# A change to a kernel

A Trainium2 kernel in Tile for eight cores. Each change is traced through the code before it is run; then its result is given, and at the end why.

## The inputs

From the reference program:

~~~python
D_MODEL = 2048
BATCH = 1
SEQ = 512
DEPTH = 1
N_MIXERS = 4
D_FF = 4 * D_MODEL
EPS = 1e-6
NEG = -1e30
FORCE = 1e30
CONV_WIDTH = 31
NSA_HEADS = 16
NSA_HEAD_DIM = D_MODEL // NSA_HEADS
NSA_KV_GROUPS = 4
NSA_HPG = NSA_HEADS // NSA_KV_GROUPS
CMP_BLOCK = 32
CMP_STRIDE = 16
SEL_BLOCK = 64
SEL_TOPK = 16
WINDOW = 512
NSA_Q_CHUNK = 32
POOL_WINDOWS = (2, 4, 8, 16)
POOL_GROUPS = len(POOL_WINDOWS)
POOL_GROUP_DIM = D_MODEL // POOL_GROUPS
MLA_HEADS = 16
MLA_NOPE_DIM = 128
MLA_ROPE_DIM = 64
MLA_V_DIM = 128
MLA_Q_RANK = 512
MLA_KV_RANK = 256
ROPE_THETA = 10000.0
MLA_Q_CHUNK = 128
N_USES = tuple((DEPTH - m + N_MIXERS - 1) // N_MIXERS for m in range(N_MIXERS))
kernel_name = "hybrid_conv_nsa_pool_mla_trunk"
~~~

The reference program's inputs, by name, type and shape, before any split over the cores:

~~~text
x: bfloat16 [1, 512, 2048]
c: bfloat16 [1, 2048]
ada_w: bfloat16 [1, 2048, 12288]
ada_b: bfloat16 [1, 12288]
norm1_g: bfloat16 [1, 2048]
norm2_g: bfloat16 [1, 2048]
mlp_w1: bfloat16 [1, 2048, 8192]
mlp_w2: bfloat16 [1, 8192, 2048]
final_g: bfloat16 [2048]
conv_w_in: bfloat16 [1, 2048, 4096]
conv_b_in: bfloat16 [1, 4096]
conv_w_dw: bfloat16 [1, 31, 2048]
conv_b_dw: bfloat16 [1, 2048]
conv_ln_g: bfloat16 [1, 2048]
conv_ln_b: bfloat16 [1, 2048]
conv_w_out: bfloat16 [1, 2048, 2048]
conv_b_out: bfloat16 [1, 2048]
nsa_w_q: bfloat16 [0, 2048, 2048]
nsa_w_kv_cmp: bfloat16 [0, 2048, 1024]
nsa_w_kv_slc: bfloat16 [0, 2048, 1024]
nsa_w_kv_win: bfloat16 [0, 2048, 1024]
nsa_cmp_pe: bfloat16 [0, 2, 32, 128]
nsa_cmp_w1: bfloat16 [0, 2, 32, 128, 128]
nsa_cmp_w2: bfloat16 [0, 2, 128, 128]
nsa_w_gate: bfloat16 [0, 2048, 48]
nsa_b_gate: bfloat16 [0, 48]
nsa_w_o: bfloat16 [0, 2048, 2048]
pool_w: bfloat16 [0, 4, 512, 512]
pool_b: bfloat16 [0, 2048]
pool_scale: bfloat16 [0, 2048]
mla_w_dq: bfloat16 [0, 2048, 512]
mla_q_norm_g: bfloat16 [0, 512]
mla_w_uq: bfloat16 [0, 512, 3072]
mla_w_dkv: bfloat16 [0, 2048, 320]
mla_kv_norm_g: bfloat16 [0, 256]
mla_w_uk: bfloat16 [0, 256, 2048]
mla_w_uv: bfloat16 [0, 256, 2048]
mla_w_o: bfloat16 [0, 2048, 2048]
~~~

## The kernel

This version passes the check below.

~~~python
import numpy as np
from ml_dtypes import bfloat16 as BF_NP
import concourse.bass as bass
import concourse.tile as tile
from concourse import mybir
CORES = ("core_a", "core_b", "hbm")
BF = mybir.dt.bfloat16
F32 = mybir.dt.float32
AF = mybir.ActivationFunctionType
OP = mybir.AluOpType
AX = mybir.AxisListType
E = mybir.EngineType
T = 512
TC = 256
NCH = T // TC
EPS = 1e-6
XW = 32 + T + 4
def input_shard_spec():
    s = {}
    s["c"] = (None, CORES)
    s["ada_w"] = (None, CORES, None)
    s["norm2_g"] = (None, CORES)
    s["mlp_w1"] = (None, None, CORES)
    s["mlp_w2"] = (None, CORES, None)
    s["final_g"] = (CORES,)
    s["conv_w_dw"] = (None, None, CORES)
    s["conv_b_dw"] = (None, CORES)
    s["conv_ln_g"] = (None, CORES)
    s["conv_ln_b"] = (None, CORES)
    s["conv_w_out"] = (None, None, CORES)
    s["conv_b_out"] = (None, CORES)
    return s
def _table():
    t = np.zeros((128, 192), BF_NP)
    t[:, :128] = np.eye(128)
    for p in range(128):
        t[p, 128 + p % 32] = 1.0
    for j in range(4):
        for m in range(8):
            k = 30 - 4 * m - j
            if k >= 0:
                t[k, 160 + j * 8 + m] = 0.5
    return t
def kernel(tc, ins, outs):
    nc = tc.nc
    out = outs[0]
    x = ins["x"][0]
    sp, act, pool, dve, pe = nc.sync, nc.scalar, nc.gpsimd, nc.vector, nc.tensor
    from contextlib import ExitStack
    es = ExitStack()
    with es:
        sb = es.enter_context(tc.sbuf_pool(name="sb", bufs=1))
        wk = es.enter_context(tc.sbuf_pool(name="wk", bufs=2))
        ps = es.enter_context(tc.psum_pool(name="ps", bufs=4))
        pt = es.enter_context(tc.psum_pool(name="pt", bufs=2))
        es.enter_context(tc.manual_schedule(engines={E.PE, E.Pool, E.SP, E.DVE, E.Activation}))
        def after(later, *earlier):
            for e in earlier:
                tc.add_manual_dep(later.ins, e.ins.name, mybir.DependencyInfo(
                    mybir.DependencyClass.Sync, mybir.DependencyReason.DATA), reason="order of the DMA queues")
        r_ada = sb.tile([128, 2, 8, 16], F32, name="r_ada")
        r_own = sb.tile([128, 8, 6], F32, name="r_own")
        r_g2 = sb.tile([128, 8, 2], F32, name="r_g2")
        r_ln = [sb.tile([128, 8, 4], F32, name=f"r_ln{c}") for c in range(NCH)]
        r_rms = [sb.tile([128, 8, 2], F32, name=f"r_rms{c}") for c in range(NCH)]
        r_vy = [sb.tile([128, 8, 2 * TC], BF, name=f"r_vy{c}") for c in range(NCH)]
        r_zf = [sb.tile([128, 8, 520], BF, name=f"r_zf{c}") for c in range(NCH)]
        shared = [r_ada[:], r_own[:], r_g2[:]] + [t[:] for g in (r_ln, r_rms, r_vy, r_zf) for t in g]
        cc = es.enter_context(tc.collective(replica_groups=[list(range(8))], shared_outs=shared, sems=25))
        sems = iter(cc.sems)
        def gather(dst, src):
            sem = next(sems)
            n = cc.remote_dma_broadcast_einops(dst, src, remote_sem=sem, repeat="R p f -> S p R f")
            cc.wait_inc(sem, n, acquire=[dst])
        def alltoall(dst, src):
            sem = next(sems)
            n = cc.remote_dma_broadcast_einops(dst, src, remote_sem=sem, rearrange="R p S f -> S p R f")
            cc.wait_inc(sem, n, acquire=[dst])
        xall = sb.tile([128, 4, 2048], BF, name="xall", tag="bigA")
        xt = [xall[:, t, :] for t in range(4)]
        ada = ins["ada_w"][0].rearrange("(k p) n -> p k n", p=128)
        adas = {}
        pend = []
        def load(dst, src, gate=None, depth=3):
            ld = sp.dma_start(dst, src)
            if gate is not None:
                after(ld, gate)
            if depth and len(pend) >= depth:
                after(ld, pend[-depth])
            pend.append(ld)
            return ld
        def load_x(t, **kw):
            load(xt[t], x[t * 128:(t + 1) * 128, :], **kw)
        def load_ada(sec, **kw):
            t = sb.tile([128, 2, 2048], BF, name=f"ada{sec}", tag="ada", bufs=3)
            adas[sec] = t
            for k in range(2):
                load(t[:, k, :], ada[:, k, sec * 2048:(sec + 1) * 2048], **kw)
        win = sb.tile([128, 16, 2, 256], BF, name="win", tag="win")
        win_d = ins["conv_w_in"][0].rearrange("(k p) (h n) -> p k h n", p=128, h=2)
        def load_win(k0, k1, **kw):
            for h in range(2):
                load(win[:, k0:k1, h, :], win_d[:, k0:k1, h, bass.ds(pid * 256, 256)], **kw)
        tab = nc.inline_tensor(_table(), name="tab")
        cst = sb.tile([128, 192], BF, name="cst")
        ident = cst[:, 0:128]
        vecc = sb.tile([2, 128], BF, name="vecc")
        vec1 = sb.tile([48, 128], BF, name="vec1")
        wd = sb.tile([31, 256], BF, name="wd")
        vec2 = sb.tile([22, 128], BF, name="vec2")
        row2 = lambda a: a.rearrange("(i p) -> i p", p=128)
        act.dma_start(cst[:], tab[:, :])
        act.dma_start(vecc[:], row2(ins["c"][0]))
        act.preload_act_table(AF.Silu)
        load_ada(1, depth=0)
        load_x(0, depth=0)
        pool.dma_start(vec1[0:16, :], ins["norm1_g"][0].rearrange("(k p) -> k p", p=128))
        pool.dma_start(vec1[16:48, :], ins["ada_b"][0, 0:4096].rearrange("(k p) -> k p", p=128))
        pool.dma_start(wd[:], ins["conv_w_dw"][0])
        pool.dma_start(vec2[0:2, :], row2(ins["norm2_g"][0]))
        pool.dma_start(vec2[6:8, :], row2(ins["conv_b_dw"][0]))
        pool.dma_start(vec2[8:10, :], row2(ins["conv_ln_g"][0]))
        pool.dma_start(vec2[10:12, :], row2(ins["conv_ln_b"][0]))
        pool.dma_start(vec2[12:14, :], row2(ins["conv_b_out"][0]))
        pid = sp.partition_id()
        load_win(0, 2, depth=0)
        ones = sb.tile([128, 1], BF, name="ones")
        dve.memset(ones[:], 1.0 / 2048)
        mhalf = sb.tile([128, 4], F32, name="mhalf")
        dve.memset(mhalf[:], -0.5)
        X = sb.tile([128, 8, XW], BF, name="X", tag="X")
        dve.memset(X[:, :, 0:40], 0.0)
        pc_ = pt.tile([128, 2], BF, name="pc_", tag="sm")
        pe.transpose(pc_[:], vecc[:], cst[0:2, 0:2])
        cs = sb.tile([128, 2], BF, name="cs")
        act.activation(cs[:], pc_[:], AF.Silu)
        p1 = pt.tile([128, 48], BF, name="p1", tag="sm")
        pe.transpose(p1[:], vec1[:], cst[0:48, 0:48])
        v1 = sb.tile([128, 48], F32, name="v1")
        dve.tensor_copy(v1[:], p1[:])
        def ada_cols(dst, sec, first=True):
            for k in range(2):
                for b in range(16):
                    pe.matmul(dst[:, b:b + 1], adas[sec][:, k, b * 128:(b + 1) * 128], cs[:, k:k + 1],
                              start=first and k == 0 and b == 0, stop=k == 1, skip_group_check=True)
        def mod_gather(slot, sec):
            pm = pt.tile([128, 16], F32, name="pm1", tag="sm")
            ada_cols(pm[:], sec)
            t = wk.tile([128, 16], F32, name="s_ada")
            done = dve.tensor_copy(t[:], pm[:])
            gather(r_ada[:, slot, :, :], t[:])
            return done
        def mod_sum(slot, sec):
            m = sb.tile([128, 16], F32, name=f"mod{sec}")
            dve.tensor_reduce(m[:], r_ada[:, slot, :, :].rearrange("p r f -> p f r"), axis=AX.X, op=OP.add)
            dve.tensor_add(m[:], m[:], v1[:, 16 + 16 * sec:32 + 16 * sec])
            return m
        sent = mod_gather(0, 1)
        load_win(2, 4, gate=sent, depth=0)
        load_x(1, depth=0)
        load_win(4, 8, depth=0)
        load_win(8, 12, depth=5)
        load_win(12, 16, depth=5)
        load_ada(0, depth=4)
        load_x(2)
        ssq = sb.tile([128, 4], F32, name="ssq")
        rs1 = sb.tile([128, 4], F32, name="rs1")
        rsb = sb.tile([128, T], F32, name="rsb")
        hT = sb.tile([128, 16, T], BF, name="hT", tag="bigB")
        xoT = sb.tile([128, 2, T], F32, name="xoT")
        a1 = sb.tile([128, 16], F32, name="a1")
        def square_x(t):
            junk = wk.tile([128, 2048], BF, name="junk", tag="o")
            act.activation(junk[:], xt[t], AF.Square, accum_out=ssq[:, t:t + 1])
        def scale_t(dst, pp, k0, n):
            dve.tensor_tensor(dst, pp, a1[:, k0:k0 + n].unsqueeze(2).broadcast_to([128, n, 128]), OP.mult)
        def transpose_x(t, pieces=1, between=None):
            pps = []
            for g in range(2):
                pp = pt.tile([128, 8, 128], BF, name="pp", tag="tp")
                for k in range(8):
                    pe.transpose(pp[:, k, :], xt[t][:, (8 * g + k) * 128:(8 * g + k + 1) * 128], ident)
                pps.append(pp)
            if between:
                between()
            for g in range(2):
                n = 8 // pieces if g == 0 else 8
                for k in range(0, 8, n):
                    scale_t(hT[:, 8 * g + k:8 * g + k + n, t * 128:(t + 1) * 128], pps[g][:, k:k + n, :], 8 * g + k, n)
        def start_scale():
            sc1 = mod_sum(0, 1)
            dve.scalar_tensor_tensor(a1[:], sc1[:], 1.0, v1[:, 0:16], OP.add, OP.mult)
        def row_scale(c):
            ms = wk.tile([128, 2], F32, name="ms")
            dve.tensor_scalar(ms[:], ssq[:, 2 * c:2 * c + 2], 1.0 / 2048, EPS, OP.mult, OP.add)
            pool.tensor_tensor(rs1[:, 2 * c:2 * c + 2], ms[:], mhalf[:, 0:2], OP.pow)
            h = halves(rs1[:, 2 * c:2 * c + 2], 2)
            bc = pt.tile([128, TC], F32, name="bcr", tag="sm")
            for b in range(2):
                bcast(bc[:, b * 128:(b + 1) * 128], h, b)
            act.copy(rsb[:, c * TC:(c + 1) * TC], bc[:])
        def halves(col, n):
            h = wk.tile([128, 2, 4], BF, name="hl")
            dve.tensor_copy(h[:, 0, 0:n], col)
            dve.tensor_sub(h[:, 1, 0:n], col, h[:, 0, 0:n])
            return h
        def bcast(dst, h, b):
            for q in range(2):
                pe.matmul(dst, h[:, q, b:b + 1].broadcast_to([128, 128]), ident, start=q == 0, stop=q == 1)
        wc = sb.tile([128, 64, 32], BF, name="wc")
        def conv_weights():
            pw = pt.tile([128, 64], F32, name="pw", tag="sm")
            for j in range(4):
                for g in range(8):
                    pe.matmul(pw[32 * j:32 * j + 32, 8 * g:8 * g + 8], wd[:, 32 * g:32 * g + 32],
                              cst[0:31, 160 + 8 * j:168 + 8 * j], start=True, stop=True)
            wt = sb.tile([128, 64], F32, name="wt")
            dve.tensor_copy(wt[:], pw[:])
            dve.tensor_tensor(wc[:], cst[:, 128:160].unsqueeze(1).broadcast_to([128, 64, 32]),
                              wt[:].unsqueeze(2).broadcast_to([128, 64, 32]), OP.mult)
        xo = sb.tile([128, 4, 256], BF, name="xo")
        fg = sb.tile([128, 256], BF, name="fg")
        wout = sb.tile([128, 16, 256], BF, name="wout", tag="wout")
        w1 = sb.tile([128, 16, 1024], BF, name="w1")
        w1_d = ins["mlp_w1"][0].rearrange("(k p) n -> p k n", p=128)
        def load_w1(half):
            for q in range(8):
                load(w1[:, 2 * q:2 * q + 2, half * 512:half * 512 + 512],
                     w1_d[:, 2 * q:2 * q + 2, half * 512:half * 512 + 512])
        def w_in_acc():
            return [ps.tile([128, 2, TC], F32, name="acc", tag="mm") for _ in range(2)]
        def w_in(c, acc, ks, b0, b1):
            for k in ks:
                v = hT[:, k, c * TC + b0 * 128:c * TC + b1 * 128]
                for i in range(2):
                    for h in range(2):
                        pe.matmul(acc[i][:, h, b0 * 128:b1 * 128], win[:, k, h, i * 128:i * 128 + 128], v,
                                  start=k == 0 and h == 0 and b0 == 0, stop=k == 15, skip_group_check=True)
        v2 = sb.tile([128, 22], F32, name="v2")
        bin_ = sb.tile([128, 4], F32, name="bin_")
        def c0_bias(sh1):
            s1 = sb.tile([128, 16], BF, name="s1")
            dve.tensor_copy(s1[:], sh1[:])
            pc = pt.tile([128, 4], F32, name="pc", tag="sm")
            for h in range(2):
                for i in range(2):
                    for k in range(16):
                        pe.matmul(pc[:, 2 * h + i:2 * h + i + 1], win[:, k, h, i * 128:i * 128 + 128], s1[:, k:k + 1],
                                  start=k == 0, stop=k == 15)
            dve.tensor_add(bin_[:], pc[:], v2[:, 2:6])
            dve.tensor_scalar_mul(bin_[:, 2:4], bin_[:, 2:4], 0.5)
        def glu_rows(c, acc):
            r = rsb[:, c * TC:(c + 1) * TC]
            gs, vs = [], []
            for i in range(2):
                g = wk.tile([128, TC], F32, name="gg", tag="x1")
                dve.tensor_mul(g[:], acc[i][:, 1, :], r)
                gs.append(g)
                v = wk.tile([128, TC], F32, name="gv", tag="rb")
                dve.tensor_mul(v[:], acc[i][:, 0, :], r)
                vs.append(v)
            return gs, vs
        def glu(c, gs, vs):
            u = wk.tile([128, 2, TC], BF, name="u")
            for i in range(2):
                act.activation(gs[i][:], gs[i][:], AF.Tanh, bias=bin_[:, 2 + i:3 + i], scale=0.5)
                act.activation(vs[i][:], vs[i][:], AF.Identity, bias=bin_[:, i:i + 1])
                dve.scalar_tensor_tensor(u[:, i, :], gs[i][:], 1.0, vs[i][:], OP.add, OP.mult)
            for g in range(4):
                for j in range(4):
                    c0 = 32 + c * TC + j
                    (act.copy if j == 3 else dve.tensor_copy)(X[32 * j:32 * j + 32, g::4, c0:c0 + TC],
                                                              u[32 * g:32 * g + 32, :, :])
        vsend = [sb.tile([128, 2, TC], BF, name=f"vsend{c}") for c in range(NCH)]
        u2s = [sb.tile([128, 2, TC], BF, name=f"u2_{c}") for c in range(NCH)]
        def conv(c):
            sq = wk.tile([128, 2, TC], BF, name="sq")
            for i in range(2):
                cp = pt.tile([128, TC], F32, name="cp", tag="tp")
                for m in range(8):
                    for g in range(4):
                        c0 = 32 + c * TC - 4 * m
                        pe.matmul(cp[32 * g:32 * g + 32, :], wc[:, (4 * i + g) * 8 + m, :],
                                  X[:, 4 * i + g, c0:c0 + TC], start=m == 0, stop=m == 7,
                                  tile_position=(0, 32 * g))
                act.activation(sq[:, i, :], cp[:], AF.Square, bias=v2[:, 6 + i:7 + i])
                dve.tensor_scalar_add(u2s[c][:, i, :], cp[:], v2[:, 6 + i:7 + i])
            return sq
        def ln_stats(c, sq):
            st = pt.tile([128, 4], F32, name="st", tag="sm")
            for f, src in enumerate((u2s[c], sq)):
                for b in range(2):
                    for i in range(2):
                        pe.matmul(st[:, 2 * f + b:2 * f + b + 1], src[:, i, b * 128:(b + 1) * 128], ones[:],
                                  start=i == 0, stop=i == 1)
            ss = wk.tile([128, 4], F32, name="ss")
            dve.tensor_copy(ss[:], st[:])
            gather(r_ln[c][:], ss[:])
        def ln_rows(c):
            t = wk.tile([128, 4], F32, name="lnt")
            dve.tensor_reduce(t[:], r_ln[c][:].rearrange("p r f -> p f r"), axis=AX.X, op=OP.add)
            m2 = wk.tile([128, 2], F32, name="m2")
            dve.tensor_mul(m2[:], t[:, 0:2], t[:, 0:2])
            var = wk.tile([128, 2], F32, name="var")
            dve.scalar_tensor_tensor(var[:], t[:, 2:4], EPS, m2[:], OP.add, OP.subtract)
            rm = wk.tile([128, 4], F32, name="rm")
            pool.tensor_tensor(rm[:, 0:2], var[:], mhalf[:, 0:2], OP.pow)
            dve.tensor_mul(rm[:, 2:4], rm[:, 0:2], t[:, 0:2])
            return halves(rm[:], 4)
        def ln_silu(c, rm):
            bc = pt.tile([128, 2, TC], F32, name="bc", tag="tp")
            for f in range(2):
                for b in range(2):
                    bcast(bc[:, f, b * 128:(b + 1) * 128], rm, 2 * f + b)
            rv = r_vy[c][:].rearrange("p r (i t) -> p r i t", i=2)
            for i in range(2):
                t1 = wk.tile([128, TC], F32, name="t1", tag="t1")
                dve.tensor_mul(t1[:], u2s[c][:, i, :], bc[:, 0, :])
                t2 = wk.tile([128, TC], F32, name="t2", tag="t2")
                dve.tensor_sub(t2[:], t1[:], bc[:, 1, :])
                act.activation(vsend[c][:, i, :], t2[:], AF.Silu, bias=v2[:, 10 + i:11 + i], scale=v2[:, 8 + i:9 + i])
                gather(rv[:, :, i, :], vsend[c][:, i, :])
        own = sb.tile([128, 8], F32, name="own")
        a2 = sb.tile([128, 2], F32, name="a2")
        gb = sb.tile([128, 2], F32, name="gb")
        g2d = sb.tile([128, 2, 128], BF, name="g2d")
        zsend = [sb.tile([128, 2 * (TC + 1)], BF, name=f"zsend{c}") for c in range(NCH)]
        x1b = sb.tile([128, 2, T], BF, name="x1b")
        def own_mods(secs, dst):
            n = len(secs)
            pm = pt.tile([128, n, 16], F32, name="pm2", tag="sm")
            for q, s in enumerate(secs):
                ada_cols(pm[:, q, :], s, q == 0)
            t = sb.tile([128, 8, n, 2], F32, name=f"s_own{n}")
            dve.tensor_copy(t[:], pm[:].rearrange("p s (r i) -> p r s i", i=2))
            alltoall(dst[:], t[:].rearrange("p r s i -> p r (s i)"))
        def own_vectors():
            p2 = pt.tile([128, 64], BF, name="p2", tag="sm")
            pe.transpose(p2[:, 0:22], vec2[:], cst[0:22, 0:22])
            dve.tensor_copy(v2[:], p2[:, 0:22])
        def own_x():
            for i in range(2):
                pp = pt.tile([128, 4, 128], BF, name="ppo", tag="tp")
                for q in range(4):
                    pe.transpose(pp[:, q, :], xo[:, q, i * 128:(i + 1) * 128], ident)
                act.copy(xoT[:, i, :], pp[:].rearrange("p q t -> p (q t)"))
        def own_mods_use():
            o = own[:, 0:6]
            dve.tensor_reduce(o, r_own[:].rearrange("p r f -> p f r"), axis=AX.X, op=OP.add)
            dve.tensor_add(o, o, v2[:, 14:20])
            dve.scalar_tensor_tensor(a2[:], own[:, 4:6], 1.0, v2[:, 0:2], OP.add, OP.mult)
            dve.tensor_mul(gb[:], own[:, 0:2], v2[:, 12:14])
            for i in range(2):
                dve.tensor_copy(zsend[0][:, i * (TC + 1) + TC:i * (TC + 1) + TC + 1], own[:, 2 + i:3 + i])
                dve.tensor_scalar_add(xoT[:, i, :], xoT[:, i, :], gb[:, i:i + 1])
        def g2_use():
            o = own[:, 6:8]
            dve.tensor_reduce(o, r_g2[:].rearrange("p r f -> p f r"), axis=AX.X, op=OP.add)
            dve.tensor_add(o, o, v2[:, 20:22])
            for i in range(2):
                dve.tensor_scalar_mul(g2d[:, i, :], ident, own[:, 6 + i:7 + i])
        def w_out(c):
            W = TC + 1 if c == 0 else TC
            sq = wk.tile([128, 2, TC], BF, name="sq")
            rv = r_vy[c][:].rearrange("p r (i t) -> p r i t", i=2)
            accs = [ps.tile([128, TC], F32, name="acco", tag="mm") for _ in range(2)]
            for kk in range(2):
                for i in range(2):
                    for r in range(8):
                        pe.matmul(accs[i][:], wout[:, 2 * r + kk, i * 128:(i + 1) * 128], rv[:, r, kk, :],
                                  start=kk + r == 0, stop=kk == 1 and r == 7)
            for i in range(2):
                x1 = wk.tile([128, TC], F32, name="x1", tag="x1")
                dve.scalar_tensor_tensor(x1[:], accs[i][:], own[:, i:i + 1], xoT[:, i, c * TC:(c + 1) * TC],
                                         OP.mult, OP.add)
                dve.tensor_scalar_mul(zsend[c][:, i * W:i * W + TC], x1[:], a2[:, i:i + 1])
                gather(r_zf[c][:, :, i * W:i * W + W], zsend[c][:, i * W:i * W + W])
                act.activation(sq[:, i, :], x1[:], AF.Square)
                act.copy(x1b[:, i, c * TC:(c + 1) * TC], x1[:])
            return sq
        def rms_stats(c, sq):
            st = pt.tile([128, 2], F32, name="st2", tag="sm")
            for b in range(2):
                for i in range(2):
                    pe.matmul(st[:, b:b + 1], sq[:, i, b * 128:(b + 1) * 128], ones[:], start=i == 0, stop=i == 1)
            ss = wk.tile([128, 2], F32, name="ss2")
            dve.tensor_copy(ss[:], st[:])
            gather(r_rms[c][:], ss[:])
        def rms_rows(c):
            t = wk.tile([128, 2], F32, name="rmt")
            dve.tensor_reduce(t[:], r_rms[c][:].rearrange("p r f -> p f r"), axis=AX.X, op=OP.add)
            dve.tensor_scalar_add(t[:], t[:], EPS)
            rm = wk.tile([128, 2], F32, name="rm2")
            pool.tensor_tensor(rm[:], t[:], mhalf[:, 0:2], OP.pow)
            return halves(rm[:], 2)
        c1 = sb.tile([128, 8], F32, name="c1")
        hidb = sb.tile([128, 8, T], BF, name="hid", tag="wout")
        late = []
        def mlp1(c, ms):
            W = TC + 1 if c == 0 else TC
            for m in ms:
                acc = ps.tile([128, 512], F32, name="acc1", tag="mm")
                for i in range(2):
                    for r in range(8):
                        pe.matmul(acc[:, 0:W], w1[:, 2 * r + i, m * 128:(m + 1) * 128],
                                  r_zf[c][:, r, i * W:i * W + W], start=i + r == 0, stop=i == 1 and r == 7)
                late.append((c, m, acc))
        def mlp1_rows(c, rm):
            rb = wk.tile([128, TC], F32, name="rb", tag="rb")
            bc = pt.tile([128, TC], F32, name="bc2", tag="tp")
            for b in range(2):
                bcast(bc[:, b * 128:(b + 1) * 128], rm, b)
            act.copy(rb[:], bc[:])
            return rb
        def mlp1_evict(rb):
            for c, m, acc in late:
                if c == 0:
                    dve.tensor_copy(c1[:, m:m + 1], acc[:, TC:TC + 1])
                t1 = wk.tile([128, TC], F32, name="t1", tag="t1")
                dve.tensor_mul(t1[:], acc[:, 0:TC], rb[:])
                t2 = wk.tile([128, TC], F32, name="t2", tag="t2")
                act.activation(t2[:], t1[:], AF.Relu, bias=c1[:, m:m + 1])
                act.activation(hidb[:, m, c * TC:(c + 1) * TC], t2[:], AF.Square)
            late.clear()
        GR = [(0, 256), (256, 128), (384, 128)]
        def y_view(q):
            t0, n = GR[q]
            c, o = t0 // TC, t0 % TC
            return r_vy[c][:, :, 2 * o:2 * o + 2 * n]
        def f_view(q):
            t0, n = GR[q]
            c, b = t0 // TC, (t0 % TC) // 128
            return r_zf[c][:, :, b * 258:b * 258 + 258 * (n // 128)]
        ysend = {}
        w2 = []
        def mlp2(q, part):
            t0, n = GR[q]
            if part == 0:
                ysend[q] = sb.tile([128, 8, 2, n], BF, name=f"ysend{q}", tag=("X", "win", "ys2")[q])
            i = part
            for s in range(8):
                d = 2 * s + i
                acc = ps.tile([128, n], F32, name="acc2", tag="mm")
                for k in range(8):
                    pe.matmul(acc[:], w2[d // 8][:, k, (d % 8) * 128:(d % 8) * 128 + 128], hidb[:, k, t0:t0 + n],
                              start=k == 0, stop=k == 7)
                (dve.tensor_copy if s % 2 else act.copy)(ysend[q][:, s, i, :], acc[:])
            alltoall(y_view(q)[:, :, i * n:i * n + n], ysend[q][:, :, i, :])
        U16 = mybir.dt.uint16
        def reduce_out(q):
            t0, n = GR[q]
            nb = n // 128
            fs = wk.tile([128, 2, 258], BF, name="fs")
            yv = y_view(q).rearrange("p r (i t) -> p r i t", i=2)
            for b in range(nb):
                acc = ps.tile([128, 256], F32, name="accf", tag="mm")
                for i in range(2):
                    o = acc[:, i * 128:(i + 1) * 128]
                    pe.matmul(o, x1b[:, i, t0 + b * 128:t0 + b * 128 + 128], ident, start=True, stop=False)
                    for r in range(8):
                        pe.matmul(o, yv[:, r, i, b * 128:b * 128 + 128], g2d[:, i, :], start=False, stop=r == 7)
                junk = wk.tile([128, 256], BF, name="junk2")
                act.activation(junk[:], acc[:], AF.Square, accum_out=fs[:, b, 256:258].bitcast(F32))
                dve.tensor_mul(fs[:, b, 0:256], acc[:], fg[:])
            gather(f_view(q).bitcast(U16), fs[:, 0:nb, :].rearrange("p b f -> p (b f)").bitcast(U16))
        def store(q):
            t0, n = GR[q]
            for b in range(n // 128):
                v = f_view(q)[:, :, b * 258:b * 258 + 258]
                t = wk.tile([128, 1], F32, name="fst")
                stat = v[:, :, 256:258].bitcast(F32)
                dve.tensor_reduce(t[:], stat.rearrange("p r o -> p (o r)"), axis=AX.X, op=OP.add)
                dve.tensor_scalar(t[:], t[:], 1.0 / 2048, EPS, OP.mult, OP.add)
                rf = wk.tile([128, 1], F32, name="rf")
                pool.tensor_tensor(rf[:], t[:], mhalf[:, 0:1], OP.pow)
                o = wk.tile([128, 8, 256], BF, name="o", tag="o")
                dve.tensor_scalar_mul(o[:], v[:, :, 0:256], rf[:])
                sp.dma_start(out[0, t0 + b * 128:t0 + b * 128 + 128, :], o[:].rearrange("p r f -> p (r f)"))
        pp0 = transpose_x(0, 2, start_scale)
        square_x(0)
        acc0 = w_in_acc()
        w_in(0, acc0, range(0, 4), 0, 1)
        conv_weights()
        square_x(1)
        transpose_x(1)
        w_in(0, acc0, range(0, 4), 1, 2)
        row_scale(0)
        w_in(0, acc0, range(4, 12), 0, 2)
        load_x(3)
        load(xo[:], x.rearrange("(t p) d -> p t d", p=128)[:, :, bass.ds(pid * 256, 256)])
        sp.dma_start(vec2[2:6, :], ins["conv_b_in"][0].rearrange("(h n) -> h n", h=2)[:, bass.ds(pid * 256, 256)]
                     .rearrange("h (i p) -> h i p", p=128))
        sp.dma_start(vec2[14:22, :], ins["ada_b"][0, 4096:].rearrange("(s n) -> s n", s=4)[:, bass.ds(pid * 256, 256)]
                     .rearrange("s (i p) -> s i p", p=128))
        for q in range(4):
            load(wout[:, 4 * q:4 * q + 4, :], ins["conv_w_out"][0].rearrange("(k p) n -> p k n", p=128)[:, 4 * q:4 * q + 4, :])
        load_ada(2)
        load_ada(3)
        w_in(0, acc0, range(12, 16), 0, 2)
        mod_gather(1, 0)
        pool.dma_start(fg[:], ins["final_g"][:].partition_broadcast(128))
        load_ada(4)
        gv0 = glu_rows(0, acc0)
        transpose_x(2)
        square_x(2)
        own_vectors()
        sh1 = mod_sum(1, 0)
        c0_bias(sh1)
        acc1 = w_in_acc()
        w_in(1, acc1, range(0, 16), 0, 1)
        glu(0, *gv0)
        transpose_x(3)
        square_x(3)
        sq0 = conv(0)
        w_in(1, acc1, range(0, 8), 1, 2)
        ln_stats(0, sq0)
        row_scale(1)
        w_in(1, acc1, range(8, 16), 1, 2)
        load_w1(0)
        gv1 = glu_rows(1, acc1)
        rm0 = ln_rows(0)
        ln_silu(0, rm0)
        glu(1, *gv1)
        own_x()
        own_mods([2, 3, 4], r_own)
        sq1 = conv(1)
        own_mods_use()
        load_w1(1)
        sqa = w_out(0)
        ln_stats(1, sq1)
        rm1 = ln_rows(1)
        ln_silu(1, rm1)
        rms_stats(0, sqa)
        load_ada(5)
        w2_d = ins["mlp_w2"][0].rearrange("(k p) n -> p k n", p=128)
        for q in range(2):
            t = sb.tile([128, 8, 1024], BF, name=f"w2_{q}", tag="bigB" if q else "bigA")
            for kk in range(8):
                load(t[:, kk:kk + 1, :], w2_d[:, kk:kk + 1, q * 1024:(q + 1) * 1024])
            w2.append(t)
        mlp1(0, [0, 1])
        rma = rms_rows(0)
        sqb = w_out(1)
        rba = mlp1_rows(0, rma)
        mlp1_evict(rba)
        mlp1(0, [2])
        rms_stats(1, sqb)
        mlp1_evict(rba)
        for m in range(3, 8):
            mlp1(0, [m])
            mlp1_evict(rba)
        rmb = rms_rows(1)
        rbb = mlp1_rows(1, rmb)
        own_mods([5], r_g2)
        for m in range(8):
            mlp1(1, [m])
            mlp1_evict(rbb)
        g2_use()
        mlp2(0, 0)
        mlp2(0, 1)
        mlp2(1, 0)
        reduce_out(0)
        mlp2(1, 1)
        store(0)
        mlp2(2, 0)
        reduce_out(1)
        mlp2(2, 1)
        store(1)
        reduce_out(2)
        store(2)
~~~

## The check

Each version is built for the chip and then run in the instruction-level simulator with its race detector on. The run must end, and the outputs must be finite and agree with the reference within bounds. A version can fail by a data race, a semaphore race, a deadlock, NaN or inf, wrong values, a read of memory that it has not written, or a refusal by the build. The simulator fills memory that was never written with NaN and refuses most reads of bytes that still belong to an earlier tile. Tile gives a tile its slot at its first write; tiles of one tag take their slots in the order in which the code first writes them, while other ready work may be reordered; a deadlock over slots is found when the kernel is built.

## Change 1, to the kernel above

~~~diff
--- before.py
+++ after.py
@@ -95,7 +95,9 @@
             t = sb.tile([128, 2, 2048], BF, name=f"ada{sec}", tag="ada", bufs=3)
             adas[sec] = t
             for k in range(2):
-                load(t[:, k, :], ada[:, k, sec * 2048:(sec + 1) * 2048], **kw)
+                for h in range(1 if sec < 2 else 2):
+                    n = 2048 if sec < 2 else 1024
+                    load(t[:, k, h * n:h * n + n], ada[:, k, sec * 2048 + h * n:sec * 2048 + h * n + n], **kw)
         win = sb.tile([128, 16, 2, 256], BF, name="win", tag="win")
         win_d = ins["conv_w_in"][0].rearrange("(k p) (h n) -> p k h n", p=128, h=2)
         def load_win(k0, k1, **kw):
@@ -109,8 +111,8 @@
         wd = sb.tile([31, 256], BF, name="wd")
         vec2 = sb.tile([22, 128], BF, name="vec2")
         row2 = lambda a: a.rearrange("(i p) -> i p", p=128)
+        act.dma_start(vecc[:], row2(ins["c"][0]))
         act.dma_start(cst[:], tab[:, :])
-        act.dma_start(vecc[:], row2(ins["c"][0]))
         act.preload_act_table(AF.Silu)
         load_ada(1, depth=0)
         load_x(0, depth=0)
@@ -134,10 +136,6 @@
         pe.transpose(pc_[:], vecc[:], cst[0:2, 0:2])
         cs = sb.tile([128, 2], BF, name="cs")
         act.activation(cs[:], pc_[:], AF.Silu)
-        p1 = pt.tile([128, 48], BF, name="p1", tag="sm")
-        pe.transpose(p1[:], vec1[:], cst[0:48, 0:48])
-        v1 = sb.tile([128, 48], F32, name="v1")
-        dve.tensor_copy(v1[:], p1[:])
         def ada_cols(dst, sec, first=True):
             for k in range(2):
                 for b in range(16):
@@ -156,6 +154,10 @@
             dve.tensor_add(m[:], m[:], v1[:, 16 + 16 * sec:32 + 16 * sec])
             return m
         sent = mod_gather(0, 1)
+        p1 = pt.tile([128, 48], BF, name="p1", tag="sm")
+        pe.transpose(p1[:], vec1[:], cst[0:48, 0:48])
+        v1 = sb.tile([128, 48], F32, name="v1")
+        dve.tensor_copy(v1[:], p1[:])
         load_win(2, 4, gate=sent, depth=0)
         load_x(1, depth=0)
         load_win(4, 8, depth=0)
@@ -183,10 +185,13 @@
                 pps.append(pp)
             if between:
                 between()
-            for g in range(2):
-                n = 8 // pieces if g == 0 else 8
-                for k in range(0, 8, n):
-                    scale_t(hT[:, 8 * g + k:8 * g + k + n, t * 128:(t + 1) * 128], pps[g][:, k:k + n, :], 8 * g + k, n)
+            tok = slice(t * 128, (t + 1) * 128)
+            n = 8 // pieces
+            for k in range(0, 8, n):
+                scale_t(hT[:, k:k + n, tok], pps[0][:, k:k + n, :], k, n)
+            scale_t(hT[:, 8:12, tok], pps[1][:, 0:4, :], 8, 4)
+            for k in range(12, 16):
+                act.activation(hT[:, k, tok], pps[1][:, k - 8, :], AF.Copy, scale=a1[:, k:k + 1])
         def start_scale():
             sc1 = mod_sum(0, 1)
             dve.scalar_tensor_tensor(a1[:], sc1[:], 1.0, v1[:, 0:16], OP.add, OP.mult)
@@ -194,7 +199,8 @@
             ms = wk.tile([128, 2], F32, name="ms")
             dve.tensor_scalar(ms[:], ssq[:, 2 * c:2 * c + 2], 1.0 / 2048, EPS, OP.mult, OP.add)
             pool.tensor_tensor(rs1[:, 2 * c:2 * c + 2], ms[:], mhalf[:, 0:2], OP.pow)
-            h = halves(rs1[:, 2 * c:2 * c + 2], 2)
+            return halves(rs1[:, 2 * c:2 * c + 2], 2)
+        def row_bcast(c, h):
             bc = pt.tile([128, TC], F32, name="bcr", tag="sm")
             for b in range(2):
                 bcast(bc[:, b * 128:(b + 1) * 128], h, b)
@@ -249,27 +255,27 @@
                                   start=k == 0, stop=k == 15)
             dve.tensor_add(bin_[:], pc[:], v2[:, 2:6])
             dve.tensor_scalar_mul(bin_[:, 2:4], bin_[:, 2:4], 0.5)
-        def glu_rows(c, acc):
-            r = rsb[:, c * TC:(c + 1) * TC]
+        def glu_rows(c, acc, b):
+            r = rsb[:, c * TC + b * 128:c * TC + b * 128 + 128]
             gs, vs = [], []
             for i in range(2):
-                g = wk.tile([128, TC], F32, name="gg", tag="x1")
-                dve.tensor_mul(g[:], acc[i][:, 1, :], r)
+                g = wk.tile([128, 128], F32, name="gg", bufs=4)
+                dve.tensor_mul(g[:], acc[i][:, 1, b * 128:b * 128 + 128], r)
                 gs.append(g)
-                v = wk.tile([128, TC], F32, name="gv", tag="rb")
-                dve.tensor_mul(v[:], acc[i][:, 0, :], r)
+                v = wk.tile([128, 128], F32, name="gv", bufs=4)
+                dve.tensor_mul(v[:], acc[i][:, 0, b * 128:b * 128 + 128], r)
                 vs.append(v)
             return gs, vs
-        def glu(c, gs, vs):
-            u = wk.tile([128, 2, TC], BF, name="u")
+        def glu(c, b, gs, vs):
+            u = wk.tile([128, 2, 128], BF, name="u")
             for i in range(2):
                 act.activation(gs[i][:], gs[i][:], AF.Tanh, bias=bin_[:, 2 + i:3 + i], scale=0.5)
                 act.activation(vs[i][:], vs[i][:], AF.Identity, bias=bin_[:, i:i + 1])
                 dve.scalar_tensor_tensor(u[:, i, :], gs[i][:], 1.0, vs[i][:], OP.add, OP.mult)
             for g in range(4):
                 for j in range(4):
-                    c0 = 32 + c * TC + j
-                    (act.copy if j == 3 else dve.tensor_copy)(X[32 * j:32 * j + 32, g::4, c0:c0 + TC],
+                    c0 = 32 + c * TC + b * 128 + j
+                    (act.copy if j == 3 and g < 3 else dve.tensor_copy)(X[32 * j:32 * j + 32, g::4, c0:c0 + 128],
                                                               u[32 * g:32 * g + 32, :, :])
         vsend = [sb.tile([128, 2, TC], BF, name=f"vsend{c}") for c in range(NCH)]
         u2s = [sb.tile([128, 2, TC], BF, name=f"u2_{c}") for c in range(NCH)]
@@ -324,7 +330,7 @@
         a2 = sb.tile([128, 2], F32, name="a2")
         gb = sb.tile([128, 2], F32, name="gb")
         g2d = sb.tile([128, 2, 128], BF, name="g2d")
-        zsend = [sb.tile([128, 2 * (TC + 1)], BF, name=f"zsend{c}") for c in range(NCH)]
+        zsend = [sb.tile([128, 2, 2, 129 - c], BF, name=f"zsend{c}") for c in range(NCH)]
         x1b = sb.tile([128, 2, T], BF, name="x1b")
         def own_mods(secs, dst):
             n = len(secs)
@@ -351,7 +357,7 @@
             dve.scalar_tensor_tensor(a2[:], own[:, 4:6], 1.0, v2[:, 0:2], OP.add, OP.mult)
             dve.tensor_mul(gb[:], own[:, 0:2], v2[:, 12:14])
             for i in range(2):
-                dve.tensor_copy(zsend[0][:, i * (TC + 1) + TC:i * (TC + 1) + TC + 1], own[:, 2 + i:3 + i])
+                dve.tensor_copy(zsend[0][:, 0, i, 128:129], own[:, 2 + i:3 + i])
                 dve.tensor_scalar_add(xoT[:, i, :], xoT[:, i, :], gb[:, i:i + 1])
         def g2_use():
             o = own[:, 6:8]
@@ -359,25 +365,30 @@
             dve.tensor_add(o, o, v2[:, 20:22])
             for i in range(2):
                 dve.tensor_scalar_mul(g2d[:, i, :], ident, own[:, 6 + i:7 + i])
-        def w_out(c):
-            W = TC + 1 if c == 0 else TC
-            sq = wk.tile([128, 2, TC], BF, name="sq")
+        def z_view(c, b):
+            W = 129 - c
+            return r_zf[c][:, :, b * 2 * W:(b + 1) * 2 * W]
+        def w_out_acc():
+            return [ps.tile([128, TC], F32, name="acco", tag="mm") for _ in range(2)]
+        def w_out(c, accs, kk, b0, b1):
             rv = r_vy[c][:].rearrange("p r (i t) -> p r i t", i=2)
-            accs = [ps.tile([128, TC], F32, name="acco", tag="mm") for _ in range(2)]
-            for kk in range(2):
-                for i in range(2):
-                    for r in range(8):
-                        pe.matmul(accs[i][:], wout[:, 2 * r + kk, i * 128:(i + 1) * 128], rv[:, r, kk, :],
-                                  start=kk + r == 0, stop=kk == 1 and r == 7)
-            for i in range(2):
-                x1 = wk.tile([128, TC], F32, name="x1", tag="x1")
-                dve.scalar_tensor_tensor(x1[:], accs[i][:], own[:, i:i + 1], xoT[:, i, c * TC:(c + 1) * TC],
-                                         OP.mult, OP.add)
-                dve.tensor_scalar_mul(zsend[c][:, i * W:i * W + TC], x1[:], a2[:, i:i + 1])
-                gather(r_zf[c][:, :, i * W:i * W + W], zsend[c][:, i * W:i * W + W])
-                act.activation(sq[:, i, :], x1[:], AF.Square)
-                act.copy(x1b[:, i, c * TC:(c + 1) * TC], x1[:])
-            return sq
+            for i in range(2):
+                for r in range(8):
+                    pe.matmul(accs[i][:, b0 * 128:b1 * 128], wout[:, 2 * r + kk, i * 128:(i + 1) * 128],
+                              rv[:, r, kk, b0 * 128:b1 * 128],
+                              start=kk + r == 0, stop=kk == 1 and r == 7, skip_group_check=True)
+        def residual(c, accs, b, sq):
+            W = 129 - c
+            x1 = wk.tile([128, 2, 128], F32, name="x1")
+            tok = slice(c * TC + b * 128, c * TC + b * 128 + 128)
+            for i in range(2):
+                dve.scalar_tensor_tensor(x1[:, i, :], accs[i][:, b * 128:b * 128 + 128], own[:, i:i + 1],
+                                         xoT[:, i, tok], OP.mult, OP.add)
+            for i in range(2):
+                dve.tensor_scalar_mul(zsend[c][:, b, i, 0:128], x1[:, i, :], a2[:, i:i + 1])
+            gather(z_view(c, b), zsend[c][:, b, :, :].rearrange("p i w -> p (i w)"))
+            act.activation(sq[:, :, b * 128:b * 128 + 128], x1[:], AF.Square)
+            act.copy(x1b[:, :, tok], x1[:])
         def rms_stats(c, sq):
             st = pt.tile([128, 2], F32, name="st2", tag="sm")
             for b in range(2):
@@ -397,13 +408,18 @@
         hidb = sb.tile([128, 8, T], BF, name="hid", tag="wout")
         late = []
         def mlp1(c, ms):
-            W = TC + 1 if c == 0 else TC
-            for m in ms:
-                acc = ps.tile([128, 512], F32, name="acc1", tag="mm")
-                for i in range(2):
-                    for r in range(8):
-                        pe.matmul(acc[:, 0:W], w1[:, 2 * r + i, m * 128:(m + 1) * 128],
-                                  r_zf[c][:, r, i * W:i * W + W], start=i + r == 0, stop=i == 1 and r == 7)
+            W = 129 - c
+            accs = [ps.tile([128, 512], F32, name="acc1", tag="mm") for m in ms]
+            for b in range(2):
+                n = W if b == 0 else 128
+                for m, acc in zip(ms, accs):
+                    zv = z_view(c, b).rearrange("p r (i w) -> p r i w", i=2)
+                    for i in range(2):
+                        for r in range(8):
+                            pe.matmul(acc[:, b * W:b * W + n], w1[:, 2 * r + i, m * 128:(m + 1) * 128],
+                                      zv[:, r, i, 0:n], start=i + r + b == 0, stop=i == 1 and r == 7,
+                                      skip_group_check=True)
+            for m, acc in zip(ms, accs):
                 late.append((c, m, acc))
         def mlp1_rows(c, rm):
             rb = wk.tile([128, TC], F32, name="rb", tag="rb")
@@ -415,9 +431,11 @@
         def mlp1_evict(rb):
             for c, m, acc in late:
                 if c == 0:
-                    dve.tensor_copy(c1[:, m:m + 1], acc[:, TC:TC + 1])
+                    dve.tensor_copy(c1[:, m:m + 1], acc[:, 128:129])
                 t1 = wk.tile([128, TC], F32, name="t1", tag="t1")
-                dve.tensor_mul(t1[:], acc[:, 0:TC], rb[:])
+                dve.tensor_mul(t1[:].rearrange("p (b t) -> p b t", b=2),
+                               acc[:, 0:2 * (129 - c)].rearrange("p (b t) -> p b t", b=2)[:, :, 0:128],
+                               rb[:].rearrange("p (b t) -> p b t", b=2))
                 t2 = wk.tile([128, TC], F32, name="t2", tag="t2")
                 act.activation(t2[:], t1[:], AF.Relu, bias=c1[:, m:m + 1])
                 act.activation(hidb[:, m, c * TC:(c + 1) * TC], t2[:], AF.Square)
@@ -436,7 +454,8 @@
         def mlp2(q, part):
             t0, n = GR[q]
             if part == 0:
-                ysend[q] = sb.tile([128, 8, 2, n], BF, name=f"ysend{q}", tag=("X", "win", "ys2")[q])
+                ysend[q] = sb.tile([128, 8, 2, n], BF, name=f"ysend{q}", tag=("X", "win", "ada")[q],
+                                   bufs=(1, 1, 3)[q])
             i = part
             for s in range(8):
                 d = 2 * s + i
@@ -476,58 +495,71 @@
                 o = wk.tile([128, 8, 256], BF, name="o", tag="o")
                 dve.tensor_scalar_mul(o[:], v[:, :, 0:256], rf[:])
                 sp.dma_start(out[0, t0 + b * 128:t0 + b * 128 + 128, :], o[:].rearrange("p r f -> p (r f)"))
-        pp0 = transpose_x(0, 2, start_scale)
         square_x(0)
+        transpose_x(0, 2, start_scale)
         acc0 = w_in_acc()
         w_in(0, acc0, range(0, 4), 0, 1)
+        square_x(1)
+        transpose_x(1, 2)
         conv_weights()
-        square_x(1)
-        transpose_x(1)
         w_in(0, acc0, range(0, 4), 1, 2)
-        row_scale(0)
-        w_in(0, acc0, range(4, 12), 0, 2)
+        w_in(0, acc0, range(4, 8), 0, 2)
+        rs = row_scale(0)
+        w_in(0, acc0, range(8, 12), 0, 2)
+        row_bcast(0, rs)
         load_x(3)
-        load(xo[:], x.rearrange("(t p) d -> p t d", p=128)[:, :, bass.ds(pid * 256, 256)])
-        sp.dma_start(vec2[2:6, :], ins["conv_b_in"][0].rearrange("(h n) -> h n", h=2)[:, bass.ds(pid * 256, 256)]
-                     .rearrange("h (i p) -> h i p", p=128))
-        sp.dma_start(vec2[14:22, :], ins["ada_b"][0, 4096:].rearrange("(s n) -> s n", s=4)[:, bass.ds(pid * 256, 256)]
-                     .rearrange("s (i p) -> s i p", p=128))
+        square_x(2)
+        sent = mod_gather(1, 0)
+        own_vecs = [sp.dma_start(vec2[2:6, :], ins["conv_b_in"][0].rearrange("(h n) -> h n", h=2)
+                                 [:, bass.ds(pid * 256, 256)].rearrange("h (i p) -> h i p", p=128)),
+                    sp.dma_start(vec2[14:22, :], ins["ada_b"][0, 4096:].rearrange("(s n) -> s n", s=4)
+                                 [:, bass.ds(pid * 256, 256)].rearrange("s (i p) -> s i p", p=128))]
+        load(xo[:], x.rearrange("(t p) d -> p t d", p=128)[:, :, bass.ds(pid * 256, 256)], gate=sent)
         for q in range(4):
             load(wout[:, 4 * q:4 * q + 4, :], ins["conv_w_out"][0].rearrange("(k p) n -> p k n", p=128)[:, 4 * q:4 * q + 4, :])
         load_ada(2)
         load_ada(3)
         w_in(0, acc0, range(12, 16), 0, 2)
-        mod_gather(1, 0)
         pool.dma_start(fg[:], ins["final_g"][:].partition_broadcast(128))
         load_ada(4)
-        gv0 = glu_rows(0, acc0)
-        transpose_x(2)
-        square_x(2)
+        gv0 = glu_rows(0, acc0, 0)
+        gv1 = glu_rows(0, acc0, 1)
+        transpose_x(2, 2)
+        square_x(3)
         own_vectors()
         sh1 = mod_sum(1, 0)
         c0_bias(sh1)
         acc1 = w_in_acc()
-        w_in(1, acc1, range(0, 16), 0, 1)
-        glu(0, *gv0)
+        w_in(1, acc1, range(0, 8), 0, 1)
         transpose_x(3)
-        square_x(3)
+        w_in(1, acc1, range(8, 16), 0, 1)
+        rs = row_scale(1)
+        glu(0, 0, *gv0)
+        glu(0, 1, *gv1)
+        w_in(1, acc1, range(0, 8), 1, 2)
+        row_bcast(1, rs)
         sq0 = conv(0)
-        w_in(1, acc1, range(0, 8), 1, 2)
+        gv2 = glu_rows(1, acc1, 0)
+        w_in(1, acc1, range(8, 16), 1, 2)
         ln_stats(0, sq0)
-        row_scale(1)
-        w_in(1, acc1, range(8, 16), 1, 2)
         load_w1(0)
-        gv1 = glu_rows(1, acc1)
+        glu(1, 0, *gv2)
+        own_x()
+        own_mods([2, 3, 4], r_own)
+        gv3 = glu_rows(1, acc1, 1)
         rm0 = ln_rows(0)
         ln_silu(0, rm0)
-        glu(1, *gv1)
-        own_x()
-        own_mods([2, 3, 4], r_own)
+        glu(1, 1, *gv3)
+        own_mods_use()
         sq1 = conv(1)
-        own_mods_use()
         load_w1(1)
-        sqa = w_out(0)
+        acco = w_out_acc()
+        w_out(0, acco, 0, 0, 2)
         ln_stats(1, sq1)
+        sqa = wk.tile([128, 2, TC], BF, name="sq")
+        for b in range(2):
+            w_out(0, acco, 1, b, b + 1)
+            residual(0, acco, b, sqa)
         rm1 = ln_rows(1)
         ln_silu(1, rm1)
         rms_stats(0, sqa)
@@ -540,7 +572,12 @@
             w2.append(t)
         mlp1(0, [0, 1])
         rma = rms_rows(0)
-        sqb = w_out(1)
+        acco = w_out_acc()
+        w_out(1, acco, 0, 0, 2)
+        sqb = wk.tile([128, 2, TC], BF, name="sq")
+        for b in range(2):
+            w_out(1, acco, 1, b, b + 1)
+            residual(1, acco, b, sqb)
         rba = mlp1_rows(0, rma)
         mlp1_evict(rba)
         mlp1(0, [2])
@@ -549,7 +586,8 @@
         for m in range(3, 8):
             mlp1(0, [m])
             mlp1_evict(rba)
-        rmb = rms_rows(1)
+            if m == 5:
+                rmb = rms_rows(1)
         rbb = mlp1_rows(1, rmb)
         own_mods([5], r_g2)
         for m in range(8):
~~~

### Trace

1. Hunks in order, alterations only.
 - `load_ada`: sections 2 to 5 load in halves of 1024 columns.
 - The `vecc` and `cst` DMAs swap on ACT.
 - `p1`/`v1` move behind `mod_gather(0, 1)`.
 - `transpose_x`: the second half is split between DVE (k 8 to 11) and ACT (k 12 to 15, `AF.Copy` with `scale=a1[:, k:k + 1]`).
 - `row_scale` is split, with a new `row_bcast`.
 - `glu_rows`/`glu` work per 128-token block; tags `gg` and `gv` get 4 slots.
 - `zsend[c]` becomes `[128, 2, 2, 129 - c]`; `own_mods_use` writes its bias column under the new index.
 - `w_out` splits into `w_out_acc`, `w_out` and `residual`; `z_view` is new.
 - `mlp1` and `mlp1_evict` use the block layout.
 - `ysend[2]` moves to tag `ada`.
 - The driver is reordered.

2. `load_ada`: for sec 2, h=0 covers columns 0:1024 and h=1 covers 1024:2048, for k=0 and 1. All 4096 elements are written. Secs 0 and 1 keep one piece of 2048. Closed by `h * n:h * n + n`.

3. Is `v1` read before its write? Its first readers are `start_scale` through `mod_sum(0, 1)` and the `a1` line. Both are called in the driver, after the moved `dve.tensor_copy(v1[:], p1[:])`. The names are closures in the same function, so the definition order holds.

4. `transpose_x`: with pieces=2, n=4, so k=0 and 4 cover hT 0:8; the DVE call covers 8:12; ACT covers 12, 13, 14, 15 from `pps[1][:, 4..7, :]`. Nothing is left out. ScalarE may read bf16 from PSUM and writes SBUF, and a per-partition fp32 scale is an ordinary operand. DVE and ACT now read the same bank of `pps[1]`, where the Trainium skill (PSUM page) counts even two reads as a collision. Tile's bank tracker serialises a same-bank pair of different engines within one tensor, and both read one tile `pp`.

5. Do the driver's queues lock? `square_x(0)` precedes the scaled copies on ACT and needs only `x(0)`. `mod_gather(1, 0)` needs ada0, loaded before `load_x(2)` on SP. `load(xo[:], ..., gate=sent)` makes SP wait for a DVE copy behind PE's `w_in` up to k=11. All sixteen `win` slices, `x(0)` and `x(1)` were issued on SP before that. `square_x(2)` needs `load_x(2)`, also earlier. No cycle appears. `square_x(3)` precedes `row_scale(1)`, so `ssq[:, 2:4]` is written.

6. Slots. `gg`: gv0 takes 2, gv1 takes 2; gv2 needs gv0's pair, released by `glu(0, 0, *gv0)` earlier in the code; gv3 needs gv1's, released by `glu(0, 1, *gv1)`. `ada` order is 1, 0, 2, 3, 4, 5, then `ysend[2]`. The seventh tile takes ada3's slot, and `own_mods([2, 3, 4], r_own)` has finished reading it by then. It is 4096 bytes in an 8192-byte slot. `mm` has four banks: two `acco`, two `acc1`, then two `acco` again after `residual(0)`. Tag `sq` has sq0, sq1, sqa, sqb in that order, with `ln_stats(0, sq0)` before sqa. SBUF adds 4 KiB for `gg`/`gv`, drops 4 KiB for `ys2` and 1 KiB for `u`.

7. Semaphores: 25 declared. Mods 2, ln 2, silu 4, own 2, `residual` 4, rms 2, mlp2 6, final 3: 25 in all. Each gather still takes its own.

8. Accumulation in `acc1`. For c=0, b=0, the first matmul has start set and writes columns 0:129. b=1 has no start anywhere (`i + r + b == 0` is false) and writes columns 129:257, whose bits the first start cleared over the bank, so its first matmul overwrites. The evict reads 0:128 and 129:257, plus column 128. Column 257 is in the rearranged view but cut by `[:, :, 0:128]`. Closed. `w_out`: kk=0, r=0 starts all 256 columns of its own bank; kk=1 adds per block. Closed. `w_in` for block 1 of acc1 also finds bits cleared by block 0's start.

9. Are all bytes of `zsend[0]` written before they are sent? Its shape is `[128, 2, 2, 129]`: indices are block b, half i and column w. The writers are:
 - `dve.tensor_scalar_mul(zsend[c][:, b, i, 0:128], ...)`, columns 0 to 127 for b=0,1 and i=0,1;
 - `dve.tensor_copy(zsend[0][:, 0, i, 128:129], own[:, 2 + i:3 + i])`, column 128 for b=0 only.
 Columns `[:, 1, 0, 128]` and `[:, 1, 1, 128]` have no writer. `zsend0` has its own name, tag and slot, and no memset touches it.

10. Who reads them? `residual(0, acco, 1, sqa)` calls `gather(z_view(c, b), zsend[c][:, b, :, :].rearrange("p i w -> p (i w)"))`. With b=1 the source is all 2·129 = 258 elements, positions 128 and 257 being the unwritten pair. For b=0 both are written; for c=1 the width is 128 and the source is full. In the old layout the two bias columns, at 256 and 513, were both written and the two gathers covered exactly 514 elements.

11. Is the pair harmless because nobody uses it? On the receiver `z_view(0, 1)` is columns 258:516 of `r_zf[0]`, and `zv[:, r, i, 0:n]` with n=128 skips the stray column. So the numbers of the result are untouched. The broadcast itself, however, reads SBUF bytes never written, which the simulator holds as NaN. A version fails by such a read whether or not the value is used. The kernel's own bitcast in `gather(f_view(q).bitcast(U16), ...)` is consistent with bf16 DMA payloads being examined for NaN; the z gather has no such view.

12. Is the destination in bounds? 516 ≤ 520 for c=0, 512 for c=1. Final `f_view` gathers reuse these bytes only after the y exchanges, as the driver order shows.

13. Weighing: the only open fault is the b=1 bias column of `zsend[0]`, met on every core and schedule at the second gather of `residual(0, ...)`. The forecast is that the run stops on a read of memory never written. A report as NaN on the way is the second choice, and a pass would need the DMA's source to go unexamined.

Verdict before the run: it reads memory that it has not written, or goes out of bounds (chance of passing: 9 in 100).

### Result

The version read memory that it had not written, or went out of bounds.

~~~text
concourse.bass_interp.WorkerFailure: Worker process crashed during simulation: 1 (exit code 1), 2 (exit code 1), 4 (exit code 1), 5 (exit code 1), 6 (exit code 1), 7 (exit code 1), 8 (exit code 1)
Worker 1 raised RuntimeError: Attempt to read data for sbuf tensor zsend0_233 (id: 53) accessed memory that's partially uninitialized
(The other workers' errors are in this exception's `raised`, and on stderr.)
~~~

## Trying a fix

Steps 9 and 10 found it: `zsend0_233` in Worker 1's message is `zsend[0]`, "partially uninitialized" at `[:, 1, i, 128]`, which the b=1 gather sends. A repair must write both columns first; `own_mods_use` already holds their natural value and runs before either `residual` block.

~~~diff
--- before.py
+++ after.py
@@ -358,5 +358,6 @@
             dve.tensor_mul(gb[:], own[:, 0:2], v2[:, 12:14])
             for i in range(2):
-                dve.tensor_copy(zsend[0][:, 0, i, 128:129], own[:, 2 + i:3 + i])
+                for b in range(2):
+                    dve.tensor_copy(zsend[0][:, b, i, 128:129], own[:, 2 + i:3 + i])
                 dve.tensor_scalar_add(xoT[:, i, :], xoT[:, i, :], gb[:, i:i + 1])
         def g2_use():
~~~

Four one-column copies now join the four 128-column writes, so each of the 516 elements of `zsend[0]` is written before the gather that sends it. `zsend[1]` has width 128 and is full already. The second copy of the column lands at 386 and 515 of `r_zf[0]`, which `mlp1` skips with n=128. No tile, slot or semaphore is added. The remaining risk is a later fault in the reordered driver or in `mlp1` that the stop concealed. Chance of passing: 87 in 100.

The patched version passed the check.

The run confirms that writing the bias column in both blocks of `zsend[0]` clears the check, and no second fault showed in it; the patched version was not run on a chip. The patch cures the unwritten read and leaves the block layout, the two sends per chunk and the driver order as the change made them. It costs two more one-column DVE copies. The try says that a repair must write both columns; that is too strict, since a layout whose block 1 has no bias columns, with a send that covers only its 256 written elements, would meet the rule too. The reordered hunks passed together; none was tested alone.

## Why change 1 failed

The deciding rule comes from the stated check: every byte that a `gather` sends must have been written, whether or not its value is used. Before the change each half of `zsend[0]` ended in its own bias column, at 256 and 513, and both were written before the sends.

The result did not depend on the two values: receivers take `zv[:, r, i, 0:n]` with n=128 for b=1, and `mlp1_evict` reads its bias from accumulator column 128, filled from block 0. By the code, a chip would carry two stray values per partition that no one reads; not run there.

The trace in hindsight. The forecast was right. Steps 9 and 10 decided it, and both hold; step 11 correctly shows the values unused.

Step 6's SBUF count holds: the old `ys2` tile `[128, 8, 2, n]` with n=128 held 2048 bf16 elements, 4096 bytes. It does not mention the tags `x1` and `rb`, which `gg` and `gv` leave, but both keep 1024 bytes per slot, so they add nothing to that count.

Step 11's remark about NaN inspection of DMA payloads rested on a guess. The message does not settle that guess, and the forecast did not need it: the simulator stopped on the uninitialised read itself.

To carry over. When a send buffer is re-laid into equal blocks so that a column used by one block exists in all, list the writers of that column for every block against the full extent each send reads.
